# A change to a kernel

A Trainium2 kernel in Tile. Each change is traced through the code before it is run; then its result is given, and at the end why.

## The inputs

From the reference program:

~~~python
D_MODEL = 1024
BATCH = 1
SEQ = 512
DEPTH = 1
CONV_WIDTH = D_MODEL
CONV_K = 3
RET_HEADS = 4
RET_QK_DIM = D_MODEL // RET_HEADS
RET_V_DIM = 2 * RET_QK_DIM
RET_QK = RET_HEADS * RET_QK_DIM
RET_V = RET_HEADS * RET_V_DIM
CHUNK = 128
ROPE_BASE = 10000.0
D_FF = -(-8 * D_MODEL // (3 * 256)) * 256
EPS = 1e-6
IN_SIZES = (CONV_WIDTH, CONV_WIDTH, CONV_WIDTH, RET_QK, RET_QK, RET_V, RET_V, D_MODEL, D_MODEL)
N_IN = sum(IN_SIZES)
kernel_name = "hybrid_shortconv_retention_gated_block"
_drawn_inputs = setup_inputs
def setup_inputs(seed: int = 0) -> dict:
    key = jax.random.key(seed)
    ks = jax.random.split(key, 16)
    f32 = jnp.float32
    def normal(k, shape, scale):
        return jax.random.normal(k, shape, f32) * scale
    def gain(k, shape):
        return 1.0 + 0.05 * jax.random.normal(k, shape, f32)
    base_logit = jnp.log(2.0 ** (5.0 + jnp.arange(RET_HEADS, dtype=f32)) - 1.0)
    return {
        "x": jax.random.normal(ks[0], (BATCH, SEQ, D_MODEL), f32),
        "g_mix": gain(ks[1], (DEPTH, D_MODEL)),
        "w_in": normal(ks[2], (DEPTH, D_MODEL, N_IN), D_MODEL ** -0.5),
        "w_conv": normal(ks[3], (DEPTH, CONV_K, CONV_WIDTH), CONV_K ** -0.5),
        "dec_f": base_logit[None] + 0.01 * jax.random.normal(ks[4], (DEPTH, RET_HEADS), f32),
        "dec_b": base_logit[None] + 0.01 * jax.random.normal(ks[5], (DEPTH, RET_HEADS), f32),
        "g_ret": gain(ks[6], (DEPTH, RET_V)),
        "w_a_out": normal(ks[7], (DEPTH, CONV_WIDTH, D_MODEL), CONV_WIDTH ** -0.5),
        "w_r_out": normal(ks[8], (DEPTH, RET_V, D_MODEL), RET_V ** -0.5),
        "w_o": normal(ks[9], (DEPTH, D_MODEL, D_MODEL), D_MODEL ** -0.5),
        "g_ffn": gain(ks[10], (DEPTH, D_MODEL)),
        "w_ff_gate": normal(ks[11], (DEPTH, D_MODEL, D_FF), D_MODEL ** -0.5),
        "w_ff_up": normal(ks[12], (DEPTH, D_MODEL, D_FF), D_MODEL ** -0.5),
        "w_ff_down": normal(ks[13], (DEPTH, D_FF, D_MODEL), D_FF ** -0.5),
        "g_final": gain(ks[14], (D_MODEL,)),
    }
def setup_inputs(seed=0):
    import zlib
    import numpy as np
    out = dict(_drawn_inputs(seed))
    spreads = {}
    factors = {'g_ret': 3.725}
    for name, (base, spread) in spreads.items():
        noise = np.random.default_rng([zlib.crc32(name.encode()), seed]).standard_normal(out[name].shape)
        drawn = base * np.exp(spread * noise) if base else spread * noise
        out[name] = __import__('jax').numpy.asarray(drawn.astype(out[name].dtype))
    for name, factor in factors.items():
        out[name] = (out[name] * factor).astype(out[name].dtype)
    return out
~~~

## The kernel

This version passes the check below. Parts that the changes do not touch are left out, as marked.

~~~python
from contextlib import ExitStack
import numpy as np
import concourse.bacc as bacc
import concourse.bass as bass
import concourse.tile as tile
from concourse import mybir
from concourse._compat import with_exitstack
from concourse.bass_utils import run_bass_kernel_spmd
from concourse.masks import make_identity
F32 = mybir.dt.float32
F32R = mybir.dt.float32r
AF = mybir.ActivationFunctionType
ALU = mybir.AluOpType
P = 128
D = 1024
S = 512
KD = D // P
NB = S // P
HEADS = 4
QK = 256
VD = 512
FF = 2816
NFB = FF // P
EPS = 1e-6
C_XC, C_GB, C_GC, C_Q, C_K, C_V, C_G, C_GA, C_GR = (
    0, 1024, 2048, 3072, 4096, 5120, 7168, 9216, 10240)
O_GFFN, O_GRET, O_CONV, N_COLS = 0, 8, 24, 48
O_W0 = 520
CH = 2048
QH = CH // 2
NQ = NFB // 2
FF_PARTS = ((0, 3), (3, 4), (7, 4))
WARM = 10
AHEAD = 2
LEAD = 4
EARLY = 3
WIDTH = {"w": 512, "x": 256, "a": 512, "o": 512, "f": 256, "d": 512}
FORMS = ("b11", "t1", "t2", "b21", "t3", "t4", "b22")
NEEDS = {"b11": "b11", "b21": "b21", "t1": "b12", "t2": "b22"}
FIRST_PRODUCTS = ((0, "b11"), (0, "b21"), (1, "b11"), (1, "b21"), (2, "b11"))
def beside(q):
    if q == 0:
        return (2, "b21"), (3, "b11")
    if q < 5:
        return None, ((q + 6) // 2, "b21" if q % 2 else "b11")
    return (q, "b21"), (q + 1, "b11") if q + 1 < NQ else None
def plan():
    out = []
    def a(name, col):
        out.append(("c", name, 0, 8, col, 256))
    def b(name, row, nk, col, nc):
        out.append(("c", name, row, nk, col, nc))
    def quad(c0, c1):
        for name in FORMS:
            for u in (0, 2):
                out.append(("q", ("w", c0, c1), name, u, 2))
    for h in range(EARLY):
        for r in (0, 512):
            b("w_in", r, 4, (C_Q + h * QK, C_K + h * QK), 512)
    for h in range(HEADS):
        quad(C_V + h * VD, C_G + h * VD)
        if h >= EARLY:
            a("w_in", C_Q + h * QK)
            a("w_in", C_K + h * QK)
    for c in (0, 512):
        quad(C_GA + c, C_GR + c)
    for c0, c1 in ((C_XC, C_GC), (C_XC + 256, C_GC + 256), (C_GB, C_GB + 256)):
        for name in FORMS:
            out.append(("q", ("x", c0, c1), name, 0, 4))
    for s in (2, 3):
        for c in (C_XC, C_GC, C_GB):
            a("w_in", c + s * 256)
    for h in range(HEADS):
        for c in (0, 512):
            b("w_r_out", h * VD, 4, c, 512)
    for kind, name in [("a", x) for x in FORMS[:6]] + [("o", "b11"), ("a", "b22")] + [
            ("o", x) for x in ("t1", "t2", "b21", "b22", "t3", "t4")]:
        for u in (0, 2):
            out.append(("q", (kind,), name, u, 2))
    def f(q, *names):
        for n in names:
            out.append(("q", ("f", q), n, 0, 4))
    for q, name in FIRST_PRODUCTS:
        f(q, name)
    for q0, n in FF_PARTS:
        for q in range(q0, q0 + n):
            between, behind = beside(q)
            f(q, "t1", "t2")
            if between:
                f(*between)
            f(q, "t3")
            if behind:
                f(*behind)
            f(q, "t4", "b22")
        units = [(name, u) for name in FORMS for u in range(0, n, 2)]
        if q0 + n == NQ:
            i = units.index(("b21", 2))
            units[i:i + 3] = units[i + 1:i + 3] + units[i:i + 1]
        for name, u in units:
            out.append(("q", ("d", q0), name, u, min(2, n - u)))
    return out
PLAN = plan()
BLOCKS = [x for x in PLAN if x[0] == "c"]
BLOCKS, FIRST = BLOCKS[1:], BLOCKS[0]
SUMMED = (("f", 0), ("f", 1), ("o",))
def parts(quad):
    return (0, 2) if quad == ("o",) else (0,)
def loads():
    out = []
    for i, x in enumerate(PLAN):
        if x[0] == "q":
            _, quad, name, u, nk = x
            need = name if quad in SUMMED else NEEDS.get(name)
            if need:
                out.append((i, quad, need, u, nk * WIDTH[quad[0]]))
    return out + [(len(PLAN), quad, "b12", u, QH) for quad in SUMMED for u in parts(quad)]
LOADS = loads()
QUARTERS = [x for x in LOADS if x[2][0] == "b"]
@with_exitstack
def block_kernel(ctx: ExitStack, tc: tile.TileContext, xw0, xw, xT, xtok, wpack, wquad, cols, decs, rot, g_ffn, g_final, out):
    nc = tc.nc
    const = ctx.enter_context(tc.tile_pool(name="const", bufs=1))
    big = ctx.enter_context(tc.tile_pool(name="big", bufs=14))
    wpool = ctx.enter_context(tc.tile_pool(name="wpool", bufs=5))
    tmp = ctx.enter_context(tc.tile_pool(name="tmp", bufs=9))
    small = ctx.enter_context(tc.tile_pool(name="small", bufs=4))
    psum = ctx.enter_context(tc.tile_pool(name="psum", bufs=8, space=bass.MemoryType.PSUM))
    misc = ctx.enter_context(tc.tile_pool(name="misc", bufs=2))
    rawp = ctx.enter_context(tc.tile_pool(name="raw", bufs=10))
    dram = ctx.enter_context(tc.tile_pool(name="dram", bufs=1, space=bass.MemoryType.DRAM))
    def misctile(n, name):
        return misc.tile([P, D + 8], F32, tag="misc", name=name)[:, 0:n]
    def bigtile(dt=F32, n=4):
        return big.tile([P, n, 512], dt, tag="big", name="big", padded_shape=[P, 4, 512])
    def t512(dt=F32):
        return tmp.tile([P, 512], dt, tag="t512", name="t512")
    def bank():
        return psum.tile([P, 512], F32, tag="bank", name="bank")
    def split(src, hi, lo, scale=None, round=None):
        if scale is None:
            first = (round or nc.scalar.copy)(hi, src)
            nc.vector.tensor_tensor(out=lo, in0=src, in1=hi.bitcast(F32), op=ALU.subtract)
        else:
            first = nc.scalar.activation(hi, src, AF.Copy, scale=scale)
            nc.vector.scalar_tensor_tensor(
                out=lo, in0=src, scalar=scale, in1=hi.bitcast(F32),
                op0=ALU.mult, op1=ALU.subtract)
        return first
    def transpose(out, src):
        for b in range(4):
            for q in range(4):
                i = src[32 * b:32 * b + 32].rearrange("p j (i q c) -> p j i q c", q=4, c=32)
                o = out[32 * q:32 * q + 32].rearrange("p i (j b c) -> p j i b c", b=4, c=32)
                nc.vector.transpose(o[:, :, :, b, :], i[:, :, :, q, :])
    pos = [0]
    block = [0]
    made = []
    ready = []
    def unit():
        hi = wpool.tile([P, QH], F32R, tag="whi", name="whi")
        lo = wpool.tile([P, QH], F32R, tag="wlo", name="wlo")
        return hi, lo
    def prefetch_block(loads, splits):
        i = block[0]
        block[0] += 1
        st = [rawtile(), rawtile()]
        units = []
        for c in range(2):
            if loads:
                loads(c)
            nc.sync.dma_start(st[c], wpack[i][:, c * QH:(c + 1) * QH])
        for c in range(2):
            hi, lo = unit()
            units.append((hi, lo))
            split(st[c], hi, lo)
            if splits:
                splits(c)
        return units
    raws = {}
    wsum = {(quad, f, u): dram.tile([P, QH], F32, name="_".join(map(str, (f, u, *quad))))
            for quad in SUMMED for u in parts(quad) for f in ("t1", "t2", "t3", "t4")}
    def quarter(quad, name, u):
        return wquad[next(i for i, x in enumerate(QUARTERS) if x[1:4] == (quad, name, u))]
    def sums_of(quads):
        return [(quad, f, g, u, add) for group in (
            (("t1", "b11", 0), ("t3", "b22", 0)), (("t1", "b12", 1), ("t3", "b12", 1)),
            (("t2", "t1", 0),), (("t2", "b22", 1),), (("t4", "t2", 0),), (("t4", "b21", 1),))
            for quad in quads for f, g, add in group for u in parts(quad)]
    steps = {"quads": sums_of(SUMMED[:2]), "heads": sums_of(SUMMED[2:])}
    def sum_step(behind, among="quads"):
        if steps[among]:
            quad, f, g, u, add = steps[among].pop(0)
            src = wsum[quad, g, u] if g[0] == "t" else quarter(quad, g, u)
            with tc.issue_after(behind.ins):
                if add:
                    nc.gpsimd.dma_start(out=wsum[quad, f, u], in_=src, accum_op=ALU.add, max_dma_last_dim=4 * CH)
                else:
                    nc.gpsimd.dma_start(wsum[quad, f, u], src)
    def rawtile():
        return rawp.tile([P, QH], F32, tag="raw", name="raw")
    loaded = [0]
    def load_raws(upto):
        while loaded[0] < len(LOADS) and LOADS[loaded[0]][0] <= upto:
            _, quad, name, u, n = LOADS[loaded[0]]
            t = rawtile()
            src = wsum[quad, name, u] if name[0] == "t" else quarter(quad, name, u)
            nc.sync.dma_start(t[:, 0:n], src[:, 0:n])
            raws[quad, name, u] = t
            loaded[0] += 1
    def prefetch_form(quad, f, u, nk):
        n = nk * WIDTH[quad[0]]
        if quad in SUMMED:
            here, more = f, None
        else:
            here = {"t1": "b11", "t2": "b11", "t4": "b11", "t3": "b12"}.get(f, f)
            more = {"t1": "b12", "t2": "b22", "t4": "b21", "t3": "b22"}.get(f)
        t = raws[quad, here, u][:, 0:n]
        if more:
            nc.vector.tensor_tensor(out=t, in0=t, in1=raws[quad, more, u][:, 0:n], op=ALU.add)
        hi, lo = unit()
        split(t, hi[:, 0:n], lo[:, 0:n])
        return [(hi, lo)]
    def prefetch(first=False, loads=None, splits=None):
        i = pos[0]
        if i >= len(PLAN):
# ... lines 226 to 230 left out
        if x[0] == "c":
            units = prefetch_block(loads, splits)
        else:
            units = prefetch_form(*x[1:])
        ready.append((x, units))
        return True
    def take():
        if not ready:
            prefetch()
        x, units = ready.pop(0)
        while sum(len(u) for _, u in ready) < AHEAD and prefetch():
            pass
        return x, units
    class Chunk:
        def __init__(self):
            x, self.units = take()
            _, _, _, self.nk, _, self.nc = x
        def w(self, k, c0, n):
            per = self.nk // 2
            hi, lo = self.units[k // per]
            o = (k % per) * self.nc + c0
            return hi[:, o:o + n], lo[:, o:o + n]
    def mm3(ps, left, right, first, last):
        (lh, ll), (rh, rl) = left, right
        nc.tensor.matmul(ps, lh, rh, start=first, stop=False)
        nc.tensor.matmul(ps, lh, rl, start=False, stop=False)
        nc.tensor.matmul(ps, ll, rh, start=False, stop=last)
    def act_pair(tiles, k, sl=slice(0, S)):
        hi, lo = tiles
        return hi[k // 4][:, k % 4, sl], lo[k // 4][:, k % 4, sl]
    def feature_major(rhs, evict, block0=0):
        c = Chunk()
        for m in range(2):
            ps = bank()
            for k in range(8):
                mm3(ps, c.w(k, m * P, P), act_pair(rhs, k), k == 0, k == 7)
            evict(block0 + m, ps)
    def token_major(lhs, row0, chunks, evict, before=None):
        pss = [bank() for _ in range(NB)]
        n = 4 * chunks
        for kk in range(n):
            if kk % 4 == 0:
                c = Chunk()
            if before:
                before(kk)
            for nb in range(NB):
                mm3(pss[nb], act_pair(lhs, row0 + kk, slice(nb * P, (nb + 1) * P)),
                    c.w(kk % 4, 0, 512), kk == 0, kk == n - 1)
        for nb in range(NB):
            evict(nb, pss[nb])
    def prod(w, x, ps, start, stop=True):
        (wh, wl), (xh, xl) = w, x
        for s in range(2):
            o = ps[:, s * 256:(s + 1) * 256]
            for k in range(4):
                c = slice(k * 256 + s * P, k * 256 + (s + 1) * P)
                for i, (l, r) in enumerate(((wh, xh), (wh, xl), (wl, xh))):
                    nc.tensor.matmul(o, l[:, c], r[:, k], start=start and s == 0 and k == 0 and i == 0,
                                     stop=stop and k == 3 and i == 2, skip_group_check=True)
    def fm_quad(forms, ev11, ev21, ev22, ev12):
        def w():
            return take()[1][0]
        a, d, b = bank(), bank(), bank()
        prod(w(), forms["a11"], a, True)
        p1 = snap(a)
        prod(w(), forms["s1"], d, True)
        prod(w(), forms["s2"], a, False)
        u2 = snap(a)
        prod(w(), forms["a12"], b, True)
        nc.vector.tensor_tensor(out=p1, in0=b, in1=p1, op=ALU.add)
        ev11(p1)
        prod(w(), forms["s3"], a, False)
        u3 = snap(a)
        nc.vector.tensor_tensor(out=u3, in0=d, in1=u3, op=ALU.subtract)
        ev22(u3)
        prod(w(), forms["a22"], a, False)
        ev21(a)
        prod(w(), forms["s4"], d, False)
        nc.vector.tensor_tensor(out=u2, in0=d, in1=u2, op=ALU.subtract)
        ev12(u2)
    def prod_tm(n, lhs, pss, start, stop=False, evict=None, part=None):
        w = []
        for u in part or range(0, n, 2):
            _, (x,) = take()
            if evict is None:
                units = ((u, x),)
            else:
                w.append((u, x))
                if u + 2 < n:
                    continue
                units = w
            for tt in range(2):
                for u0, (wh, wl) in units:
                    for k in range(u0, min(u0 + 2, n)):
                        c = slice((k - u0) * 512, (k - u0 + 1) * 512)
                        xh, xl = lhs(k, slice(tt * P, (tt + 1) * P))
                        for i, (l, r) in enumerate(((xh, wh), (xh, wl), (xl, wh))):
                            nc.tensor.matmul(pss[tt], l, r[:, c], start=start and k == 0 and i == 0,
                                             stop=stop and k == n - 1 and i == 2, skip_group_check=True)
                if evict:
                    evict(tt)
    def snap(ps):
        t = t512()
        nc.scalar.copy(t, ps)
        return t
    def strassen(n, forms, ev11, ev21, ev22, ev12, behind=None):
        a, d, b = ([bank(), bank()] for _ in range(3))
        prod_tm(n, forms["a11"], a, True)
# ... lines 339 to 343 left out
        for tt in range(2):
# ... lines 345 to 348 left out
        for tt in range(2):
# ... lines 350 to 354 left out
        for tt in range(2):
# ... lines 356 to 359 left out
        for tt in range(2):
            nc.vector.tensor_tensor(out=u2[tt], in0=d[tt], in1=u2[tt], op=ALU.subtract)
            ev12(tt, u2[tt])
    def of(pair, o=0):
        return lambda k, sl: tuple(t[:, k, sl.start + o:sl.stop + o] for t in pair)
    cols_sb = const.tile([P, N_COLS], F32, name="cols_sb")
# ... lines 366 to 369 left out
    for _ in range(WARM):
        nc.tensor.matmul(warm, ones_b[:, 0:P], ones_b, start=True, stop=True)
    ones = const.tile([P, P], F32, name="ones")
    nc.vector.memset(ones, 1.0)
    ones_r = const.tile([P, P], F32R, name="ones_r")
# ... lines 375 to 380 left out
    def quarters():
        return ([bigtile(F32R), bigtile(F32R)], [bigtile(F32R), bigtile(F32R)])
# ... lines 383 to 385 left out
    def x_in(k):
        return x0 if k == 0 else xw_sb[k][:, 256:768] if k < 4 else xs[1][:, k - 4, :]
    def split_x(k):
        split(x_in(k), xu[0][k // 4][:, k % 4, :], xu[1][k // 4][:, k % 4, :], gmix[:, k:k + 1])
# ... lines 390 to 393 left out
    units = [unit(), unit()]
    def split_w(k, half, src, round=None):
        hi, lo = units[k // 2]
        o = k % 2 * 512 + half * 256
        made.append(split(src, hi[:, o:o + 256], lo[:, o:o + 256], round=round))
# ... lines 399 to 408 left out
    def load_x(k):
        nc.sync.dma_start(xs[1][:, k - 4:k - 2, :], xT[:, k - 4:k - 2, :])
    def split_two(k):
        split_x(k)
        split_x(k + 1)
# ... lines 414 to 416 left out
    ident = const.tile([P, P], F32, name="ident")
    make_identity(nc, ident)
    mhalf = const.tile([P, 8], F32, name="mhalf")
    nc.gpsimd.memset(mhalf, -0.5)
    class SumSq:
        def __init__(self):
            self.acc = None
        def add(self, src):
            sq = t512()
            nc.scalar.activation(sq, src, AF.Square)
            if self.acc is None:
                self.acc = t512()
                nc.vector.tensor_copy(self.acc, sq)
            else:
                nc.vector.tensor_tensor(out=self.acc, in0=self.acc, in1=sq, op=ALU.add)
        def split(self):
            self.hi, self.lo = t512(F32R), t512(F32R)
            split(self.acc, self.hi, self.lo)
        def rstd_tokens(self):
# ... lines 436 to 440 left out
            r = small.tile([P, NB], F32, tag="rtok", name="rtok", bufs=2)
            v = small.tile([P, NB], F32, tag="rtokv", name="rtokv", bufs=2)
# ... lines 443 to 451 left out
        def rstd_row(self):
            ps = bank()
            nc.tensor.matmul(ps, ones_r, self.diag[0], start=True, stop=False)
            nc.tensor.matmul(ps, ones_r, self.diag[1], start=False, stop=True)
            return ps
# ... lines 457 to 475 left out
    def kept(name):
        return dram.tile([P, 4, 512], F32, name=name)
    tabs = [dram.tile([P, 896], F32, name=f"tab{h}") for h in range(HEADS)]
# ... lines 479 to 483 left out
    zd = [[dram.tile([P, n, 4, 256], F32, name=f"z{i}{n}{j}") for i in range(2)]
          for j, n in enumerate((2, 2, 2, 1))]
    def keep(dst, src):
        hi, lo = t512(F32R), t512(F32R)
        split(src, hi, lo)
        for d, t in zip(dst, (hi, lo)):
            store(d, t.bitcast(F32))
    def store(dst, t):
        return nc.gpsimd.dma_start(dst, t)
# ... lines 493 to 495 left out
        pss = [bank() for _ in range(4)]
# ... lines 497 to 524 left out
    def form_tile():
        t = big.tile([P, 2, 4, 256], F32R, tag="big", name="xform", padded_shape=[P, 2, 4, 256])
        return t[:, 0], t[:, 1]
    def sums(a11, a12, a21, a22):
        out = {}
        for name, o, in0, in1, op in (
                ("s1", a22, a21, a22, ALU.subtract), ("s3", a21, a11, a21, ALU.subtract),
                ("s2", a11, a22, a11, ALU.subtract), ("s4", a12, a12, a11, ALU.add)):
            nc.vector.tensor_tensor(out=o, in0=in0, in1=in1, op=op)
            out[name] = form_tile()
            split(o, *out[name])
        return out
    xf = sums(*(xs[i][:, :, o:o + 256] for o in (0, 256) for i in range(2)))
    for n, i, o in (("a11", 0, 0), ("a12", 1, 0), ("a22", 1, 256)):
        xf[n] = tuple(t[i][:, :, o:o + 256] for t in xg)
    xforms = {n: of(t) for n, t in xf.items()}
    dec = const.tile([P, 8], F32, name="dec")
    nc.sync.dma_start(dec, decs)
    lw = const.tile([P, 6, 8], F32, name="lw")
# ... lines 544 to 558 left out
    lgam = const.tile([P, 8], F32, name="lgam")
    nc.vector.tensor_scalar_min(lgam, dec, 0.0)
    nc.vector.tensor_tensor(out=lgam, in0=lgam, in1=lw[:, 4], op=ALU.subtract)
    nc.vector.tensor_scalar_mul(lgam[:, 4:8], lgam[:, 4:8], -1.0)
    def rotate(h, j, t1, t2, table):
        cos, sin = table[:, 0, :], table[:, 1, :]
        for i, (c1, c2, op) in enumerate(((cos, sin, ALU.subtract), (sin, cos, ALU.add))):
            a, b = t512(), t512()
            nc.vector.tensor_tensor(out=a, in0=t1, in1=c1, op=ALU.mult)
            nc.vector.tensor_tensor(out=b, in0=t2, in1=c2, op=ALU.mult)
            nc.vector.tensor_tensor(out=a, in0=a, in1=b, op=op)
            keep([t[:, 2 * j + i, :] for t in qkd[h]], a)
# ... lines 571 to 573 left out
    held = [(h, j) for h in range(EARLY) for j in range(2)]
    def turn_one():
        if held:
            h, j = held.pop(0)
            rotate(h, j, early[h][:, 2 * j, :], early[h][:, 2 * j + 1, :], rcn)
    def do_qk(h):
        for j in range(2):
            pss = []
            feature_major(xg, lambda m, ps: pss.append(ps))
            rotate(h, j, *pss, rcs)
    def do_quad(left, right, func, func_left=None):
        def ev_sum(dst, o, f):
            def ev(tt, t):
                if f:
                    nc.scalar.activation(t, t, f)
                last = store(dst[:, o + tt, :], t)
                if tt and not o:
                    sum_step(last)
            return ev
        def ev21(tt, ps):
            t = t512()
            nc.scalar.activation(t, ps, func_left or AF.Copy)
            last = store(left[:, 2 + tt, :], t)
            if tt:
                turn_one()
                sum_step(last)
        strassen(4, xforms, ev_sum(left, 0, func_left), ev21, ev_sum(right, 2, func), ev_sum(right, 0, func))
    decays()
# ... lines 602 to 609 left out
    def conv(m, b, u, c):
        nc.scalar.activation(c, u[:, 0:512], AF.Copy, scale=wconv[:, 3 * b:3 * b + 1])
        for tap in (1, 2):
            nc.vector.scalar_tensor_tensor(
                out=c, in0=u[:, tap:tap + 512], scalar=wconv[:, 3 * b + tap:3 * b + tap + 1],
                in1=c, op0=ALU.mult, op1=ALU.add)
    def u_tile():
        u = misctile(2 * 514, "u").rearrange("p (m n) -> p m n", m=2)
        nc.vector.memset(u[:, :, 0:1], 0.0)
        nc.vector.memset(u[:, :, 513:514], 0.0)
        return u
    def z_forms(s, z):
        x1, x2 = z[:, :, 0:256], z[:, :, 256:512]
        def put(j, t):
            n = t.shape[1]
            hl = [t512(F32R)[:, 0:256 * n].rearrange("p (f t) -> p f t", f=n) for _ in range(2)]
            split(t, *hl)
            for d, x in zip(zd[j], hl):
                store(d[:, :, s, :], x.bitcast(F32))
        v, w = (t512().rearrange("p (f t) -> p f t", f=2) for _ in range(2))
        put(0, x1)
        for o, a, b, op in ((v[:, 0], x2[:, 0], x2[:, 1], ALU.subtract), (v[:, 1], x1[:, 0], x2[:, 0], ALU.subtract),
                            (w[:, 0], v[:, 0], x1[:, 0], ALU.subtract), (w[:, 1], x1[:, 1], w[:, 0], ALU.add)):
            nc.vector.tensor_tensor(out=o, in0=a, in1=b, op=op)
        put(1, v)
        put(2, w)
        put(3, x2[:, 1:2])
    def do_mix(s):
        us, c = [], bigtile()[:, 0:2, :]
        feature_major(xg, lambda m, ps: us.append(snap(ps)))
        u = u_tile()
        def ev_c(m, ps):
            nc.vector.tensor_tensor(out=u[:, m, 1:513], in0=ps, in1=us[m], op=ALU.mult)
            conv(m, 2 * s + m, u[:, m], c[:, m])
        feature_major(xg, ev_c)
        def ev_b(m, ps):
            nc.vector.tensor_tensor(out=c[:, m], in0=ps, in1=c[:, m], op=ALU.mult)
        feature_major(xg, ev_b)
        z_forms(s, c)
    T1, T2 = slice(0, 256), slice(256, 512)
    def halves(t):
        return t.rearrange("p (m t) -> p m t", m=2)
    def mix_quads():
# ... lines 653 to 655 left out
            def ev21(ps):
                nc.vector.tensor_tensor(out=u[:, :, 257:513], in0=halves(ps), in1=halves(got["c2"]), op=ALU.mult)
            def ev12(t):
                nc.vector.tensor_tensor(out=u[:, :, 1:257], in0=halves(got["x1"]), in1=halves(t), op=ALU.mult)
# ... lines 660 to 662 left out
        def times(s, t):
            def ev(b):
                o = c[:, s, :, t]
                nc.vector.tensor_tensor(out=o, in0=halves(b), in1=o, op=ALU.mult)
            return ev
        fm_quad(xf, times(0, T1), times(0, T2), times(1, T2), times(1, T1))
        for s in range(2):
            z_forms(s, c[:, s])
    def load(src, dt=F32):
        t = bigtile(dt)
        nc.sync.dma_start(t if dt == F32 else t.bitcast(F32), src)
        return t
    def load_head(h):
        tab = misctile(896, "tab")
        nc.sync.dma_start(tab, tabs[h])
        return [load(t, F32R) for t in qkd[h]], tab, load(vd[h]), load(sgd[h])
    def do_scores(qk, tab):
        p = (bigtile(F32R), bigtile(F32R))
        for mb in range(NB):
            ps = bank()
            for d in range(2):
                sl = slice(mb * P, (mb + 1) * P)
                mm3(ps, (qk[0][:, 2 + d, sl], qk[1][:, 2 + d, sl]), (qk[0][:, d, :], qk[1][:, d, :]),
                    d == 0, d == 1)
            t = t512()
            o = (3 - mb) * P
            nc.vector.scalar_tensor_tensor(out=t, in0=ps, scalar=QK ** -0.5, in1=tab[:, o:o + 512],
                                           op0=ALU.mult, op1=ALU.mult)
            split(t, p[0][:, mb, :], p[1][:, mb, :])
        return p
    def split_v(v):
        vv = (bigtile(F32R), bigtile(F32R))
        for k in (0, 2):
            split(v[:, k:k + 2, :], vv[0][:, k:k + 2, :], vv[1][:, k:k + 2, :])
        return vv
    def do_pv(p, vv, sg):
        for nb in range(NB):
            ps = bank()
            sl = slice(nb * P, (nb + 1) * P)
            for mb in range(NB):
                mm3(ps, (p[0][:, mb, sl], p[1][:, mb, sl]), (vv[0][:, mb, :], vv[1][:, mb, :]),
                    mb == 0, mb == NB - 1)
            st = small.tile([P, 6], F32, tag="bnst", name="bnst")
            mv = small.tile([P, 4], F32, tag="bnmv", name="bnmv")
            nc.vector.bn_stats(st, ps)
            nc.vector.bn_aggr(mv[:, 0:2], st)
            nc.vector.tensor_scalar_add(mv[:, 2:3], mv[:, 1:2], EPS)
            power = nc.gpsimd.tensor_tensor(out=mv[:, 3:4], in0=mv[:, 2:3], in1=mhalf[:, 0:1], op=ALU.pow)
            sum_step(power, "heads")
            t = sg[:, nb, :]
            nc.vector.scalar_tensor_tensor(out=t, in0=ps, scalar=mv[:, 0:1], in1=t,
                                           op0=ALU.subtract, op1=ALU.mult)
            nc.scalar.activation(t, t, AF.Copy, scale=mv[:, 3:4])
    def do_t(h, t):
        tt = bigtile()
        transpose(tt, t)
        yr = (bigtile(F32R), bigtile(F32R))
        for eb in range(4):
            split(tt[:, eb, :], yr[0][:, eb, :], yr[1][:, eb, :], gret[:, 4 * h + eb:4 * h + eb + 1])
        return [yr[0]], [yr[1]]
    def load_z(groups):
        for j in groups:
            names = (("a11", "a12"), ("s1", "s3"), ("s2", "s4"), ("a22",))[j]
            t = [big.tile([P, 2, 4, 256], F32R, tag="big", name="zform") for _ in names]
            parts = t if len(names) == 2 else [t[0][:, 0:1], t[0][:, 1:2]]
            for x, d in zip(parts, zd[j]):
                nc.gpsimd.dma_start(x.bitcast(F32), d)
            for i, name in enumerate(names):
                zf[name] = of([x[:, i] for x in parts])
    ysum, zf = [], {}
    def do_wr(h, yr):
        if h == 0:
            ysum.extend([bigtile(), bigtile()])
        for half in range(2):
            def ev(nb, ps):
                t = ysum[half][:, nb, :]
                if h == 0:
                    nc.scalar.copy(t, ps)
                else:
                    nc.vector.tensor_tensor(out=t, in0=ps, in1=t, op=ALU.add)
                if h == HEADS - 1:
                    nc.vector.tensor_tensor(out=t, in0=t, in1=sgr[half][:, nb, :], op=ALU.mult)
# ... lines 745 to 749 left out
    do_mix(2)
    yr = None
    for h in range(HEADS):
        if h < HEADS - 1:
            nxt = load_head(h + 1)
        else:
            load_z((0,))
        do_pv(p, vv, sg)
        t = sg
        if h < HEADS - 1:
            p = do_scores(nxt[0], nxt[1])
            vv, sg = split_v(nxt[2]), nxt[3]
        else:
            load_z((1, 2))
        new = do_t(h, t)
        if h == 0:
            do_mix(3)
        else:
            if h == HEADS - 1:
                sgr = [load(t) for t in grd]
# ... lines 770 to 776 left out
    def merge(half, o):
        def ev(tt, ya):
            t = sga[half][:, o + tt, :]
            nc.vector.tensor_tensor(out=t, in0=ya, in1=t, op=ALU.mult)
            nc.vector.tensor_tensor(out=t, in0=t, in1=ysum[half][:, o + tt, :], op=ALU.add)
        return ev
    M, m32 = {}, {}
    def turn(half, th):
        name = f"a{th + 1}{half + 1}"
        if not m32:
            t = [bigtile(), bigtile()]
            for j in range(4):
                m32[f"a{j // 2 + 1}{j % 2 + 1}"] = t[j // 2][:, j % 2 * 2:j % 2 * 2 + 2, :].rearrange(
                    "p a (b c) -> p (a b) c", c=256)
        if name != "a21":
            M[name] = form_tile()
        for tt in range(2):
            ps = bank()
            for k in range(4):
                nc.tensor.transpose(ps[:, k * P:(k + 1) * P], sga[half][:, 2 * th + tt, k * P:(k + 1) * P], ident)
            ps = ps.rearrange("p (k t) -> p k t", k=4)
            sl = slice(tt * P, (tt + 1) * P)
            if name != "a21":
                split(ps, *(t[:, :, sl] for t in M[name]))
            nc.scalar.copy(m32[name][:, :, sl], ps)
    def form(out, name, o, in0, in1, op):
        nc.vector.tensor_tensor(out=o, in0=in0, in1=in1, op=op)
        out[name] = form_tile()
        split(o, *out[name])
    y = [bigtile(), bigtile()]
    for half in range(2):
        nc.sync.dma_start(y[half], xtok[:, :, half * 512:(half + 1) * 512])
    ydr = dram.tile([S, D], F32, name="ydr")
    gb = misctile(D, "gb")
    nc.sync.dma_start(gb, g_ffn)
    XF, xf32 = {}, {}
    acs = [small.tile([P, 6], F32, tag="fin", name="ac") for _ in range(NB)]
    hs = [None] * NB
    def join(nb, half, ps, op=ALU.add):
        yt = y[half][:, nb, :]
        nc.vector.tensor_tensor(out=yt, in0=yt, in1=ps, op=op)
    def complete(nb, half, last):
        yt, ac = y[half][:, nb, :], acs[nb]
        nc.sync.dma_start(ydr[nb * P:(nb + 1) * P, half * 512:(half + 1) * 512], yt)
        nc.scalar.activation(t512(), yt, AF.Square, accum_out=ac[:, last:last + 1])
        if not last:
            nc.vector.tensor_scalar(out=ac[:, 3:4], in0=ac[:, 0:1], scalar1=1.0 / D, scalar2=EPS,
                                    op0=ALU.mult, op1=ALU.add)
            return
        nc.vector.scalar_tensor_tensor(out=ac[:, 4:5], in0=ac[:, 1:2], scalar=1.0 / D,
                                       in1=ac[:, 3:4], op0=ALU.mult, op1=ALU.add)
        nc.gpsimd.tensor_tensor(out=ac[:, 5:6], in0=ac[:, 4:5], in1=mhalf[:, 0:1], op=ALU.pow)
        hs[nb] = [t512(), t512()]
        for j, h in enumerate(hs[nb]):
            nc.vector.scalar_tensor_tensor(out=h, in0=y[j][:, nb, :], scalar=ac[:, 5:6],
                                           in1=gb[:, j * 512:(j + 1) * 512], op0=ALU.mult, op1=ALU.mult)
    def tr_o(nb):
        th, o = nb // 2, (nb % 2) * P
        if nb % 2 == 0:
            t = bigtile()
            for q in range(2):
                XF[q, th] = form_tile()
                xf32[q, th] = t[:, 2 * q:2 * q + 2, :].rearrange("p a (b c) -> p (a b) c", c=256)
        for q in range(2):
            ps = bank()
            for k in range(4):
                nc.tensor.transpose(ps[:, k * P:(k + 1) * P], hs[nb][q][:, k * P:(k + 1) * P], ident)
            ps = ps.rearrange("p (k t) -> p k t", k=4)
            hi, lo = (t[:, :, o:o + P] for t in XF[q, th])
            nc.scalar.copy(hi, ps)
            nc.scalar.copy(xf32[q, th][:, :, o:o + P], ps)
            nc.vector.tensor_tensor(out=lo, in0=ps, in1=hi.bitcast(F32), op=ALU.subtract)
    po = {}
    def behind(i):
        if i == 5:
            turn(0, 0)
            return
        turn(1, 1)
        po["a"] = [bank(), bank()]
        prod_tm(4, of(M["a11"]), po["a"], True, False, lambda tt: join(tt, 0, po["a"][tt]))
        turn(0, 1)
        form(M, "s1", m32["a22"], m32["a21"], m32["a22"], ALU.subtract)
        form(M, "s2", m32["a22"], m32["a22"], m32["a11"], ALU.subtract)
    strassen(4, zf, merge(0, 0), merge(0, 2), merge(1, 2), merge(1, 0), behind)
    a, d, b = po["a"], [bank(), bank()], [bank(), bank()]
    prod_tm(4, of(M["s1"]), d, True, False, lambda tt: join(2 + tt, 1, d[tt]))
    def ev(tt):
        join(tt, 1, a[tt], ALU.subtract)
        if tt == 0:
            turn(1, 0)
    prod_tm(4, of(M["s2"]), a, False, False, ev)
    form(M, "s4", m32["a12"], m32["a12"], m32["a22"], ALU.add)
    def ev(tt):
        join(tt, 0, b[tt])
        complete(tt, 0, 0)
    prod_tm(4, of(M["a12"]), b, True, True, ev)
    form(M, "s3", m32["a21"], m32["a11"], m32["a21"], ALU.subtract)
    def ev(tt):
        join(tt, 1, d[tt])
        complete(tt, 1, 1)
    prod_tm(4, of(M["s4"]), d, False, True, ev)
    def ev(tt):
        join(2 + tt, 1, a[tt], ALU.subtract)
        complete(2 + tt, 1, 0)
        if tt == 0:
            tr_o(0)
    prod_tm(4, of(M["s3"]), a, False, False, ev)
    def ev(tt):
        join(2 + tt, 0, a[tt])
        complete(2 + tt, 0, 1)
        if tt == 0:
            tr_o(1)
    prod_tm(4, of(M["a22"]), a, False, True, ev)
    part_of = {q: (q0, n) for q0, n in FF_PARTS for q in range(q0, q0 + n)}
    act = {}
    gates = {}
    def act_tiles(names):
        hi, lo = bigtile(F32R), bigtile(F32R)
        for j, n in enumerate(names):
            act[n] = tuple(t[:, 2 * j:2 * j + 2, :].rearrange("p a (b c) -> p (a b) c", c=256) for t in (hi, lo))
        return hi.rearrange("p (f a) (b c) -> p f (a b) c", f=2, c=256), \
            lo.rearrange("p (f a) (b c) -> p f (a b) c", f=2, c=256)
    def gated(q, th, g, u):
        q0, _ = part_of[q]
        i = q - q0
        if not gates.get(q0):
            t = bigtile(F32R)
            gates[q0] = [act_tiles(("a11", "a12")), act_tiles(("s1", "s3")), act_tiles(("s2", "s4"))]
            act["a22"] = tuple(t[:, 2 * j:2 * j + 2, :].rearrange("p a (b c) -> p (a b) c", c=256)
                               for j in range(2))
        s = t512()
        nc.scalar.activation(s, g, AF.Silu)
        nc.vector.tensor_tensor(out=s, in0=u, in1=s, op=ALU.mult)
        def both(j, t):
            split(t.rearrange("p (s t) -> p s t", s=2), *(x[:, :, i, :] for x in gates[q0][j]))
        E, O = slice(0, 256), slice(256, 512)
        if th == 1:
            split(s[:, O], *(x[:, i, :] for x in act["a22"]))
        else:
            both(0, s)
        gates[q, th] = s
        if (q, 1 - th) not in gates:
            return
        x1, x2 = gates.pop((q, 0)), gates.pop((q, 1))
        v, w = t512(), t512()
        for o, a, b, op in ((v[:, E], x2[:, E], x2[:, O], ALU.subtract), (v[:, O], x1[:, E], x2[:, E], ALU.subtract),
                            (w[:, E], v[:, E], x1[:, E], ALU.subtract), (w[:, O], x1[:, O], w[:, E], ALU.add)):
            nc.vector.tensor_tensor(out=o, in0=a, in1=b, op=op)
        both(1, v)
        both(2, w)
    heads_of = {}
    def first_tokens(q, name):
        _, (w,) = take()
        ps = bank()
        if name == "b11":
            prod(w, XF[0, 0], ps, True)
            heads_of[q] = {"a": ps, "p1": snap(ps)}
        else:
            prod(w, XF[1, 0], ps, True)
            g = heads_of[q]["p1"]
            nc.vector.tensor_tensor(out=g, in0=ps, in1=g, op=ALU.add)
    def pair(q):
        st = heads_of[q]
        a, d = st["a"], bank()
        between, behind = beside(q)
        _, (w,) = take()
        if between:
            prod(w, XF["s1"], d, True)
            _, (w,) = take()
            prod(w, XF["s2"], a, False)
            u2 = snap(a)
            first_tokens(*between)
        else:
            _, (w2,) = take()
            prod(w2, XF["s2"], a, False)
            u2 = snap(a)
            prod(w, XF["s1"], d, True)
        _, (w,) = take()
        prod(w, XF["s3"], a, False)
        u3 = snap(a)
        nc.vector.tensor_tensor(out=u3, in0=d, in1=u3, op=ALU.subtract)
        if behind:
            first_tokens(*behind)
        _, (w,) = take()
        prod(w, XF[1, 1], a, False)
        gated(q, 1, a, u3)
        _, (w,) = take()
        prod(w, XF["s4"], d, False)
        nc.vector.tensor_tensor(out=u2, in0=d, in1=u2, op=ALU.subtract)
        gated(q, 0, st["p1"], u2)
    def add_y(t, nb, half):
        nc.gpsimd.dma_start(out=ydr[nb * P:(nb + 1) * P, half * 512:(half + 1) * 512], in_=t, accum_op=ALU.add)
    def act_forms():
        return {name: of(t) for name, t in act.items()}
    def down(n):
        strassen(n, act_forms(), lambda tt, t: add_y(t, tt, 0), lambda tt, ps: add_y(snap(ps), 2 + tt, 0),
                 lambda tt, t: add_y(t, 2 + tt, 1), lambda tt, t: add_y(t, tt, 1))
    first_tokens(*FIRST_PRODUCTS[0])
    tr_o(2)
    first_tokens(*FIRST_PRODUCTS[1])
    tr_o(3)
    a11, a12, a21, a22 = xf32[0, 0], xf32[1, 0], xf32[0, 1], xf32[1, 1]
    form(XF, "s1", a22, a21, a22, ALU.subtract)
    first_tokens(*FIRST_PRODUCTS[2])
    form(XF, "s2", a22, a22, a11, ALU.subtract)
    first_tokens(*FIRST_PRODUCTS[3])
    form(XF, "s3", a21, a11, a21, ALU.subtract)
    first_tokens(*FIRST_PRODUCTS[4])
    form(XF, "s4", a12, a12, a22, ALU.add)
    for q0, n in FF_PARTS:
        for q in range(q0, q0 + n):
            pair(q)
        if q0 + n < NQ:
            down(n)
    y = [bigtile(), bigtile()]
    def rows(nb, half):
        return ydr[nb * P:(nb + 1) * P, half * 512:(half + 1) * 512]
    for half in (1, 0):
        nc.sync.dma_start(y[half][:, 2:4, :], ydr[2 * P:, half * 512:(half + 1) * 512].rearrange("(n p) c -> p n c", p=P))
    gf = misctile(D, "gf")
    nc.sync.dma_start(gf, g_final)
    acs = [small.tile([P, 8], F32, tag="fin", name="fin") for _ in range(NB)]
    done = [0] * NB
    def snap_y(ps, nb, half, sign):
        yt = y[half][:, nb, :]
        nc.scalar.activation(yt, ps, AF.Copy, scale=sign)
        nc.gpsimd.dma_start(out=yt, in_=rows(nb, half), accum_op=ALU.add)
    def to_y(ps, nb, half):
        yt, ac, i = y[half][:, nb, :], acs[nb], done[nb]
        add = nc.vector.tensor_tensor(out=yt, in0=ps, in1=yt, op=ALU.add)
        sq = t512()
        square = nc.scalar.activation(sq, yt, AF.Square, accum_out=ac[:, i:i + 1])
        if i == 0:
            nc.gpsimd.tensor_scalar(out=ac[:, 4:5], in0=ac[:, 0:1], scalar1=1.0 / D, scalar2=EPS,
                                    op0=ALU.mult, op1=ALU.add)
        done[nb] += 1
        return add, square
    def rms(nb):
        ac = acs[nb]
        nc.vector.scalar_tensor_tensor(out=ac[:, 5:6], in0=ac[:, 1:2], scalar=1.0 / D,
                                       in1=ac[:, 4:5], op0=ALU.mult, op1=ALU.add)
        nc.gpsimd.tensor_tensor(out=ac[:, 7:8], in0=ac[:, 5:6], in1=mhalf[:, 0:1], op=ALU.pow)
    def gain(nb, half):
        yt = y[half][:, nb, :]
        nc.vector.tensor_tensor(out=yt, in0=yt, in1=gf[:, half * 512:(half + 1) * 512], op=ALU.mult)
    def put(nb, src, half):
        last, other = y[half][:, nb, :], y[1 - half][:, nb, :]
        r = acs[nb][:, 7:8]
        nc.vector.scalar_tensor_tensor(out=last, in0=src, scalar=r, in1=gf[:, half * 512:(half + 1) * 512],
                                       op0=ALU.mult, op1=ALU.mult)
        nc.scalar.activation(other, other, AF.Copy, scale=r)
        for t, j, q in ((last, half, nc.sync), (other, 1 - half, nc.scalar if nb == 1 else nc.sync)):
            q.dma_start(out[nb * P:(nb + 1) * P, j * 512:(j + 1) * 512], t)
    forms = act_forms()
    a, d, b = ([bank(), bank()] for _ in range(3))
    prod_tm(n, forms["a11"], a, True)
    for tt in range(2):
        snap_y(a[tt], tt, 0, 1.0)
    prod_tm(n, forms["s1"], d, True)
    prod_tm(n, forms["s2"], a, False)
    for tt in range(2):
        snap_y(a[tt], tt, 1, -1.0)
    prod_tm(n, forms["a12"], b, True, part=(0,))
    prod_tm(n, forms["s3"], a, False)
    for tt in range(2):
        yt = y[1][:, 2 + tt, :]
        nc.vector.tensor_tensor(out=yt, in0=yt, in1=a[tt], op=ALU.subtract)
    prod_tm(n, forms["a12"], b, False, True, part=(2,))
    for tt in range(2):
        to_y(d[tt], 2 + tt, 1)
    for tt in range(2):
        nc.vector.tensor_tensor(out=d[tt], in0=d[tt], in1=y[1][:, tt, :], op=ALU.add)
    for tt in range(2):
        to_y(b[tt], tt, 0)
    held = []
    def ev_a(tt):
        add, square = to_y(a[tt], 2 + tt, 0)
        gain(2 + tt, 1)
        if tt:
            with tc.issue_after(add.ins), tc.issue_after(square.ins):
                put(2, y[0][:, 2, :], 0)
        rms(2 + tt)
        gain(tt, 0)
    def ev_d(tt):
        square = nc.scalar.activation(t512(), d[tt], AF.Square, accum_out=acs[tt][:, 1:2])
        rms(tt)
        if tt == 0:
            with tc.issue_after(square.ins):
                put(3, y[0][:, 3, :], 0)
        put(tt, d[tt], 1)
    prod_tm(n, forms["a22"], a, False, True, ev_a)
    prod_tm(n, forms["s4"], d, False, True, ev_d)
def weight_block(arrays, name, row, nk, col, ncol):
    cols = [col] if isinstance(col, int) else col
    blk = np.concatenate([arrays[name][row:row + nk * P, c:c + ncol // len(cols)] for c in cols], axis=1)
    return blk.reshape(nk, P, ncol)
def pack_weights(arrays):
    out = np.empty((len(BLOCKS), P, CH), np.float32)
    for i, (_, name, row, nk, col, ncol) in enumerate(BLOCKS):
        out[i] = weight_block(arrays, name, row, nk, col, ncol).transpose(1, 0, 2).reshape(P, CH)
    return out
def pack_quads(w_in, w_a, w_o, gate, up, down):
    out = np.zeros((len(QUARTERS), P, QH), np.float32)
    for i, (_, (kind, *q), name, u, n) in enumerate(QUARTERS):
# ... lines 1081 to 1087 left out
        elif kind == "f":
            w = (gate, up)[c].reshape(2, 4, P, NQ, 256)[r, :, :, q[0]]
        else:
            w = down.reshape(NQ, 2, P, 2, 512)[q[0] + u:q[0] + u + n // 512, r, :, c]
        out[i, :, :n] = w.transpose(1, 0, 2).reshape(P, n)
    return out
def rotation():
    pos = np.arange(S, dtype=np.float32)
    e = -np.arange(0, QK, 2, dtype=np.float32) / np.float32(QK)
    freqs = np.power(np.float64(10000.0), e.astype(np.float64)).astype(np.float32)
    ang = (freqs[:, None] * pos[None, :]).astype(np.float64)
    return np.stack([np.cos(ang), np.sin(ang)], axis=1).astype(np.float32)
def by_partition(v, n):
    return v.reshape(n, P).T
def kernel(**inputs):
# ... lines 1103 to 1107 left out
    ], axis=1)
    decs = np.broadcast_to(np.concatenate([a["dec_f"][0], a["dec_b"][0]])[None], (P, 8))
    xT = a["x"][0].T.reshape(KD, P, S)
    w0 = weight_block(w, *FIRST[1:])
    arrays = {
        "xw0": np.concatenate([xT[0], by_partition(a["g_mix"][0], 8), w0[0, :, :256], w0[3, :, 256:]], axis=1),
        "xw": np.concatenate([w0[:3, :, 256:], xT[1:4], w0[1:, :, :256]], axis=2),
        "xT": np.ascontiguousarray(xT[4:].transpose(1, 0, 2)),
        "xtok": np.ascontiguousarray(a["x"][0].reshape(NB, P, D).transpose(1, 0, 2)),
        "wpack": pack_weights(w),
        "wquad": pack_quads(w["w_in"], w["w_a_out"], w["w_o"], w["w_ff_gate"], w["w_ff_up"], w["w_ff_down"]),
        "cols": np.ascontiguousarray(cols),
        "decs": np.ascontiguousarray(decs),
        "rot": rotation(),
        "g_ffn": np.ascontiguousarray(np.broadcast_to(a["g_ffn"][0][None], (P, D))),
        "g_final": np.ascontiguousarray(np.broadcast_to(a["g_final"][None], (P, D))),
    }
    nc = bacc.Bacc("TRN2", target_bir_lowering=False, num_devices=1, dynamic_dma_scratch_size=2048)
    args = [nc.dram_tensor(n, v.shape, F32, kind="ExternalInput").ap() for n, v in arrays.items()]
    args.append(nc.dram_tensor("y", (S, D), F32, kind="ExternalOutput").ap())
    with tile.TileContext(nc) as tc:
        block_kernel(tc, *args)
    r = run_bass_kernel_spmd(nc, [arrays], core_ids=[0])
    return r.results[0]["y"].reshape(1, S, D)
~~~

## The check

Each version is built for the chip and then run in the instruction-level simulator with its race detector on. The run must end, and the outputs must be finite and agree with the reference within bounds. A version can fail by a data race, a semaphore race, a deadlock, NaN or inf, wrong values, a read of memory that it has not written, or a refusal by the build. The simulator fills memory that was never written with NaN and refuses most reads of bytes that still belong to an earlier tile. Tile gives a tile its slot at its first write; tiles of one tag take their slots in the order in which the code first writes them, while other ready work may be reordered; a deadlock over slots is found when the kernel is built. The race detector takes semaphore waits and drains, with what follows from them, as order. Queue order serves between TensorE's matmuls and transposes, except in the row-tile case below; on another engine it does not order a compute instruction's write after an earlier compute instruction's read, whatever the distance. It also counts as data races, when nothing orders them, two engines on one PSUM bank and 32-partition quadrant, reads included; two matmuls from different row tiles of one tiling mode into one bank and quadrant; and two Pool instructions in which different Q7 cores both read or both write the same 16 partitions, the cores being counted from each operand's start partition. A wait on an engine's compute instruction covers its earlier compute instructions. Most reads of SBUF or PSUM bytes last written under another tensor's name are refused, padding included.

## Change 1, to the kernel above

~~~diff
--- before.py
+++ after.py
@@ -37,12 +37,12 @@
 WIDTH = {"w": 512, "x": 256, "a": 512, "o": 512, "f": 256, "d": 512}
 FORMS = ("b11", "t1", "t2", "b21", "t3", "t4", "b22")
 NEEDS = {"b11": "b11", "b21": "b21", "t1": "b12", "t2": "b22"}
-FIRST_PRODUCTS = ((0, "b11"), (0, "b21"), (1, "b11"), (1, "b21"), (2, "b11"))
+FIRST_PRODUCTS = ((0, "b11"), (0, "b21"), (1, "b11"), (1, "b21"), (2, "b11"), (2, "b21"))
 def beside(q):
     if q == 0:
-        return (2, "b21"), (3, "b11")
-    if q < 5:
-        return None, ((q + 6) // 2, "b21" if q % 2 else "b11")
+        return (3, "b11"), (3, "b21")
+    if q < 6:
+        return None, ((q + 7) // 2, "b11" if q % 2 else "b21")
     return (q, "b21"), (q + 1, "b11") if q + 1 < NQ else None
 def plan():
     out = []
@@ -136,10 +136,11 @@
         return tmp.tile([P, 512], dt, tag="t512", name="t512")
     def bank():
         return psum.tile([P, 512], F32, tag="bank", name="bank")
+    low_of = [None]
     def split(src, hi, lo, scale=None, round=None):
         if scale is None:
             first = (round or nc.scalar.copy)(hi, src)
-            nc.vector.tensor_tensor(out=lo, in0=src, in1=hi.bitcast(F32), op=ALU.subtract)
+            low_of[0] = nc.vector.tensor_tensor(out=lo, in0=src, in1=hi.bitcast(F32), op=ALU.subtract)
         else:
             first = nc.scalar.activation(hi, src, AF.Copy, scale=scale)
             nc.vector.scalar_tensor_tensor(
@@ -803,6 +804,7 @@
         nc.vector.tensor_tensor(out=o, in0=in0, in1=in1, op=op)
         out[name] = form_tile()
         split(o, *out[name])
+        return low_of[0]
     y = [bigtile(), bigtile()]
     for half in range(2):
         nc.sync.dma_start(y[half], xtok[:, :, half * 512:(half + 1) * 512])
@@ -837,15 +839,16 @@
             for q in range(2):
                 XF[q, th] = form_tile()
                 xf32[q, th] = t[:, 2 * q:2 * q + 2, :].rearrange("p a (b c) -> p (a b) c", c=256)
+        pss = []
         for q in range(2):
             ps = bank()
             for k in range(4):
                 nc.tensor.transpose(ps[:, k * P:(k + 1) * P], hs[nb][q][:, k * P:(k + 1) * P], ident)
-            ps = ps.rearrange("p (k t) -> p k t", k=4)
-            hi, lo = (t[:, :, o:o + P] for t in XF[q, th])
-            nc.scalar.copy(hi, ps)
-            nc.scalar.copy(xf32[q, th][:, :, o:o + P], ps)
-            nc.vector.tensor_tensor(out=lo, in0=ps, in1=hi.bitcast(F32), op=ALU.subtract)
+            pss.append(ps.rearrange("p (k t) -> p k t", k=4))
+            last = split(pss[q], *(t[:, :, o:o + P] for t in XF[q, th]))
+        with tc.issue_after(last.ins):
+            for q in range(2):
+                nc.scalar.copy(xf32[q, th][:, :, o:o + P], pss[q])
     po = {}
     def behind(i):
         if i == 5:
@@ -877,15 +880,15 @@
     prod_tm(4, of(M["s4"]), d, False, True, ev)
     def ev(tt):
         join(2 + tt, 1, a[tt], ALU.subtract)
+        if tt:
+            tr_o(0)
         complete(2 + tt, 1, 0)
-        if tt == 0:
-            tr_o(0)
     prod_tm(4, of(M["s3"]), a, False, False, ev)
     def ev(tt):
+        if tt == 0:
+            tr_o(1)
         join(2 + tt, 0, a[tt])
         complete(2 + tt, 0, 1)
-        if tt == 0:
-            tr_o(1)
     prod_tm(4, of(M["a22"]), a, False, True, ev)
     part_of = {q: (q0, n) for q0, n in FF_PARTS for q in range(q0, q0 + n)}
     act = {}
@@ -977,12 +980,15 @@
     tr_o(3)
     a11, a12, a21, a22 = xf32[0, 0], xf32[1, 0], xf32[0, 1], xf32[1, 1]
     form(XF, "s1", a22, a21, a22, ALU.subtract)
+    low = form(XF, "s2", a22, a22, a11, ALU.subtract)
     first_tokens(*FIRST_PRODUCTS[2])
-    form(XF, "s2", a22, a22, a11, ALU.subtract)
     first_tokens(*FIRST_PRODUCTS[3])
-    form(XF, "s3", a21, a11, a21, ALU.subtract)
+    with tc.issue_after(low.ins):
+        low = form(XF, "s3", a21, a11, a21, ALU.subtract)
     first_tokens(*FIRST_PRODUCTS[4])
-    form(XF, "s4", a12, a12, a22, ALU.add)
+    with tc.issue_after(low.ins):
+        form(XF, "s4", a12, a12, a22, ALU.add)
+    first_tokens(*FIRST_PRODUCTS[5])
     for q0, n in FF_PARTS:
         for q in range(q0, q0 + n):
             pair(q)
~~~

### Trace

1. The hunks, in order.
- `FIRST_PRODUCTS` gains `(2, "b21")`; `beside` is re-indexed. Touches `PLAN`, `LOADS`, `QUARTERS`, `heads_of`, tags "bank", "t512", "raw".
- `split` records its unscaled subtract in `low_of[0]`; no new instruction.
- `form` returns `low_of[0]`.
- `tr_o`: hi/lo go through `split`; both `xf32` copies move behind `last`, with `issue_after`. Two banks are live together.
- `tr_o(0)` moves to tt=1 of the s3 product, `tr_o(1)` ahead of `join(2, 0, ...)`.
- Tail: form s2 moves ahead of `FIRST_PRODUCTS[2]`; s3 and s4 get `issue_after`; a sixth `first_tokens` is added.

2. Is every first product made once, b11 before b21, before its use? Before the loop: q=0,1,2 both. `beside(0)`: (3,b11), (3,b21). q=1: 8//2=4, b11. q=2: 9//2=4, b21. q=3: (5,b11). q=4: 11//2=5, b21. q=5: 12//2=6, b11. q=6: (6,b21), (7,b11). q=10: (10,b21), None since NQ=11. `pair(q)` reads `heads_of[q]["a"]` at entry and `p1` at the closing `gated(q, 0, ...)`; for q≥6 the b21 add comes as `between`, ahead of that. All 22 products are covered.

3. Do takes match `PLAN`? `plan()` and `pair` both call `beside`: t1, t2, between, t3, behind, t4, b22 against the takes s1/s2, between, s3, behind, `XF[1, 1]`, s4. The head takes six units for six entries. `pack_quads` enumerates `QUARTERS`, and `quarter` looks up by key, so the packing follows the new order.

4. In-place raw sums. For q≥2, `t1` is `raws[b11] += raws[b12]`, after the b11 unit was split from the same tile; b11 precedes t1 in `PLAN` for every q, and Tile orders the write after the split's reads. `t4` reads `raws[b21]`, loaded earlier still. No stale read arises here.

5. Tag "raw", `bufs=10`. During pair(0), held long: f2 b11, b21, f3 b11, b21, four tiles against three before. During pair(1): those plus f4 b11, five against four before (f2 pair, f3 pair: four at pair(1), behind (3,b21)). During pair(2): f2 b11, b21, b12, b22, f3 pair, f4 pair: 8. Before the change the same point held those less f4 b21: behind(2) was (4,b11), so 7. The lookahead (`LEAD = 4`) is applied in `prefetch`, whose lines are left out. Four entries past (4,b21) are f2 t4, f2 b22, d b11, d b11: two more loads give 10 at most, while f2 b12 frees after the t3 add. It fits on the printed lines, narrowly. At pair(3): f3 four, f4 two, f5 b11 is 7; pair(4): f4 four, f5 two.

6. Tag "bank", 8 slots. Accumulators `a` stay open until their own pair.
- Head: a0, a1, a2, plus two for `tr_o` or one b21 bank.
- pair(0): a0, a1, a2, d, a3 (between), b21 bank (behind): 6.
- pair(1): a1, a2, a3, d, a4: 5.
- pair(2): a2, a3, a4, d, b21 bank: 5.
- `down(3)`: a3 and a4 held, as `(4,b11)` was also held before; `strassen` takes 6: 8 exactly. a2 and d of pair(2) are released by `gated` and the u2 subtract, which do not depend on `down`.
- `down(4)` after pair(6): a7 plus 6 is 7. pair(5) holds a5, d, a6.
The count never passes 8.

7. Banks around the moved `tr_o`. At s3, tt=1: `a` (2) live, `b` and `d` finished by their joins; two transposition banks make 4. At a22, tt=0 likewise. The two banks free after the `xf32` copies, which are queued behind `last`, whose bank is already written.

8. Who writes `hs` before `tr_o` reads it? `hs[0]`, `hs[1]` come from `complete(tt, 1, 1)` in the s4 product, earlier than both moved calls. `hs[2]`, `hs[3]` come from `complete(2 + tt, 0, 1)`, before `tr_o(2)`, `tr_o(3)`. `tr_o(0)` still runs before `tr_o(1)`, so `XF[q, 0]` exists. Columns 0:128 and 128:256 of each form are both written before `first_tokens` reads `XF[0, 0]`.

9. `tr_o` on PSUM. `split` without scale emits `nc.scalar.copy(hi, ps)` and a VectorE subtract with one PSUM input; `first` is the ScalarE copy of q=1. The Trainium skill, "PSUM — Partial Sum Buffer", states that two engines reading one bank and quadrant at once collide. The later ScalarE copy of `pss[q]` and the VectorE subtract read the same bank; both are accesses of one Tile PSUM tile, and Tile serialises same-bank pairs of two engines within a tensor. The order hi copy, subtract, xf32 copy follows code order, with no cycle. The `issue_after` edge points to an earlier-traced instruction.

10. `issue_after(low.ins)`. `low` is the VectorE subtract of form s2, traced before the block. The edges put form s3's two VectorE instructions behind it, and s4's behind s3's. All edges point backwards in trace order. The form arithmetic keeps its order s1, s2, s3, s4, so `a22`, `a21`, `a12` hold the same values. `first_tokens` reads `XF[0, 0]` and `XF[1, 0]`, not `xf32`, so moving s2 alters no operand.

11. Tag "t512", `bufs=9`. Live in pair(0) after between: p1 of 0,1,2,3, u2: 5; u3: 6; `s` of `gated(0, 1)`: 7, after which u3 dies: 6; second `s`: 7, then p1_0 and u2 die: 5; v, w: 7. pair(1): p1 of 1,2,3,4, u2, u3, s: 7. `down(3)` holds p1_3 and p1_4, as before the change, where (4,b11) was snapped in pair(2). Head: `hs[0..1]` 4 tiles, a Square scratch, then `hs[2]` after `tr_o(0)`, `tr_o(1)` are traced, `hs[3]`, p1_0: at most 9 only if no transposition has run, and those need no t512 slot. No slot cycle appears.

12. Tag "big", 14 slots. `tr_o(0)` allocates its three tiles one half-product later, and form s2 allocates its tile after the `M` forms are finished. The number of tiles is unchanged; the xf32 tile is now first written after both XF tiles, which the code's order defines consistently.

13. Values. Each `a` bank is opened by `prod(..., True)` with `start` on s=0 only, in its own bank; the b21 product uses a fresh bank and is added to `p1`. Only timing of these products moves. For q=0,1 the DRAM sums are loaded by name, written by `sum_step` long before.

14. Weighing. No printed line yields a certain fault. The tight places are banks at 8 of 8 in `down(3)`, unchanged in count, and "raw" near 10 in pair(2), which could only show as a build deadlock. The riskiest new access is `nc.scalar.copy(xf32[...], pss[q])` beside the VectorE subtract on the same bank, closed by `ps = bank()` being one tracked tile per bank. The version is expected to pass.

Verdict before the run: it passes the check (chance of passing: 80 in 100).

### Result

The version deadlocked.

~~~text
DeadlockException: Deadlock detected!
Tile raw_6974 (needed by I-6975, InstDMACopy from kernel.py::208) is waiting for a slot of tag 'raw' (without tag= or offset=, a tile's tag is its name) of pool 'raw' (bufs=10); all of that tag's slots are held by raw_6164, raw_6233, raw_6431, raw_6645, raw_6758, raw_6765, raw_6821, raw_6855, raw_6887, raw_6922.
If the tiles on a line above must be live at the same time, raise bufs= for their tag or give some of them another tag.
  line 1134, in kernel: with tile.TileContext(nc) as tc:
~~~

## Trying a fix

The build finds no slot for `raw_6974`: ten tiles hold `bufs=10`. Recounted, and likely since the prefetch lines are left out, `raw_6164`, `raw_6233`, `raw_6431` and `raw_6645` are b11 and b21 of q=3 and q=4. The other six, `raw_6758` to `raw_6922`, are b11, b12 and b22 of `down(3)` for q0=0, two units each; `raw_6974` is its first b21. `prefetch_form` keeps b11 for t4, b12 for t3 and b22 for b22, all behind b21. Step 5 omitted these. The re-indexed `beside(2)` set this off by adding `(4, "b21")`: four tiles stay across the down product, against three before. The repair must keep that fourth tile out. Slots are scarce, so moving this product behind the down product is preferred to a larger pool.

~~~diff
--- before.py
+++ after.py
@@ -42,6 +42,8 @@
     if q == 0:
         return (3, "b11"), (3, "b21")
+    if q == 2:
+        return None, None
     if q < 6:
-        return None, ((q + 7) // 2, "b11" if q % 2 else "b21")
+        return (4, "b21") if q == 3 else None, ((q + 7) // 2, "b11" if q % 2 else "b21")
     return (q, "b21"), (q + 1, "b11") if q + 1 < NQ else None
 def plan():
~~~

Across the first down product only q=3's pair and q=4's b11 stay, the same three raw tiles as in the passing version. `plan()` and `pair` both read `beside`, so the takes still match, and q=4's b21 precedes its use. In `pair(3)` six raw tiles and five banks are needed. The down product still peaks tightly, at the old count, so scheduling could expose a wait there; the moved `tr_o` copies could hide another fault. A pass is more likely than not. Chance of passing: 77 in 100.

The patched version passed the check.

The run confirms that dropping q=4's b21 from the carried tiles ends the deadlock; it was not run on a chip. The patch cures the shortage for the check and gives up the `(4, "b21")` product inside pair(2). "must keep that fourth tile out" is too strong: by the count, any three carried tiles leave a slot for the first b21 load, though only these three were run. "five banks are needed" in `pair(3)` is false: a3, a4, d and one of b21 or a5 make four. Naming the ten tiles leaned on left-out prefetch lines; the count of four and six rests on printed ones. No run tested the `tr_o` or `issue_after` hunks alone.

## Why change 1 failed

The rule that decides the case is the check's: tiles of one tag are first written in code order. So the "whi" tiles of `t3`, `t4` and `b22` come after those of b21, and their splits cannot free b12, b11 or b22 for the first b21 load. With three carried tiles that load takes the tenth slot. The `t4` add for u=0 first-writes no tile, so it likely runs early and frees its b21 for u=2; this protected the kernel before the change.

On a chip. The build stops while the instructions are being ordered, so no program exists and nothing reaches a chip.

The trace in hindsight. Step 5 looked at the right tag and stopped one phase short. It counted pair(0) to pair(4), ended pair(2) with "It fits on the printed lines, narrowly", and jumped to pair(3) without counting "raw" in `down(3)`, although steps 6 and 11 visited `down(3)` for banks and "t512". It assumed that the peak lay inside a pair and depended on `LEAD`.

The printed `units = [(name, u) for name in FORMS for u in range(0, n, 2)]` with `NEEDS` gives six "d" tiles before the first b21 load. Step 5 had itself noted f4 b21 as the extra tile, and the shortage holds whatever the lookahead. The patched version moves that tile behind `down(3)`, and it passes.

Two statements are false. "f2 b12 frees after the t3 add": `here` is b12 for `t3`, so it frees only after the split. Step 14's "No printed line yields a certain fault" falls with step 5.

To carry over. When a change pulls a load-and-use earlier and its pool tile is read again later, recount that tag at every phase between the two uses, including phases the diff does not touch. Add the carried tiles to that phase's own minimum, and check whether each release waits on a first write ordered behind the blocked load.
